# A change to a kernel

A Trainium2 kernel in raw Bass. Each change is traced through the code before it is run; then its result is given, and at the end why.

## The inputs

From the reference program:

~~~python
D_MODEL = 2048
BATCH = 1
SEQ = 512
DEPTH = 2
N_MEM = 256
Q_BLOCK = 128
RMS_EPS = 1e-6
NEG_INF = -1e30
MAX_POS_OFFSET = 1024
S5_WIDTH = 1024
S5_GROUP = 16
S5_GROUPS = S5_WIDTH // S5_GROUP
S5_STATE = 64
S5_DT_MIN = 1e-3
S5_DT_MAX = 1e-1
FOX_HEADS = 8
FOX_HEAD_DIM = 128
FOX_WIDTH = FOX_HEADS * FOX_HEAD_DIM
FOX_FORGET_BIAS = 2.0
MEM_HEADS = 4
MEM_HEAD_DIM = 128
MEM_WIDTH = MEM_HEADS * MEM_HEAD_DIM
MLA_HEADS = 8
MLA_Q_RANK = 512
MLA_KV_RANK = 512
MLA_NOPE = 128
MLA_ROPE = 64
MLA_V = 128
MLA_WIDTH = MLA_HEADS * MLA_V
ROPE_THETA = 10000.0
NSA_HEADS = 8
NSA_KV_GROUPS = 2
NSA_HEAD_DIM = 128
NSA_WIDTH = NSA_HEADS * NSA_HEAD_DIM
NSA_KV = NSA_KV_GROUPS * NSA_HEAD_DIM
NSA_CMP_LEN = 32
NSA_CMP_STRIDE = 16
NSA_CMP_HIDDEN = 256
NSA_SLC_BLOCK = 64
NSA_SLC_TOPK = 16
NSA_WINDOW = 512
FORCE_SCORE = 1e6
T5_BUCKETS = 32
T5_MAX_DIST = 1024
N_EVEN = (DEPTH + 1) // 2
N_ODD = DEPTH // 2
EVEN_IN = sum(EVEN_SPLITS)
ODD_IN = sum(ODD_SPLITS)
~~~

The reference program's inputs, by name, type and shape:

~~~text
x: float32 [1, 512, 2048]
mem: float32 [1, 256, 2048]
positions: int32 [1, 512]
norm_g: float32 [2, 2048]
mem_norm_g: float32 [2048]
final_norm_g: float32 [2048]
t5_table: float32 [32, 8]
w_out: float32 [2, 2560, 2048]
mem_w_kv: float32 [2, 2048, 1024]
even_w_in: float32 [1, 2048, 7176]
s5_lam_re: float32 [1, 64, 64]
s5_lam_im: float32 [1, 64, 64]
s5_log_dt: float32 [1, 64]
s5_b_re: float32 [1, 64, 64, 16]
s5_b_im: float32 [1, 64, 64, 16]
s5_c_re: float32 [1, 64, 16, 64]
s5_c_im: float32 [1, 64, 16, 64]
s5_d: float32 [1, 64, 16]
s5_w_glu: float32 [1, 1024, 1024]
fox_b_f: float32 [1, 8]
odd_w_in: float32 [1, 2048, 6744]
mla_g_cq: float32 [1, 512]
mla_g_ckv: float32 [1, 512]
mla_w_uq: float32 [1, 512, 1536]
mla_w_ukv: float32 [1, 512, 2048]
nsa_cmp_pe: float32 [1, 2, 32, 128]
nsa_cmp_w1: float32 [1, 2, 4096, 256]
nsa_cmp_w2: float32 [1, 2, 256, 128]
~~~

## The kernel

This version passes the check below. Parts that the changes do not touch are left out, as marked.

~~~python
import numpy as np
import math
from contextlib import ExitStack
import concourse.bass as bass
from concourse import mybir
F32 = mybir.dt.float32
F32R = mybir.dt.float32r
I32 = mybir.dt.int32
BF16 = mybir.dt.bfloat16
ACT = mybir.ActivationFunctionType
ALU = mybir.AluOpType
AX = mybir.AxisListType.X
# ... lines 13 to 22 left out
KD = D // P
MIX = 2560
KM = MIX // P
EPS = 1e-6
# ... lines 27 to 29 left out
def const_inputs():
    half = 32
    inv_freq = (np.float32(10000.0) ** (-np.arange(half, dtype=np.float32) / np.float32(half))).astype(np.float32)
# ... lines 33 to 41 left out
def build(nc, a):
    x, mem = a["x"][0], a["mem"][0]
    out = a["out"][0]
    with ExitStack() as ctx:
# ... lines 46 to 63 left out
        S = sb("S", [P, 16384])
# ... lines 65 to 69 left out
        PS = ctx.enter_context(nc.psum_tensor("PS", [P, 8, 512], F32))
# ... lines 71 to 73 left out
        slot_used = sem("slot_used")
        banks_free = sem("banks_free")
        bank_done = sem("bank_done")
        stored = sem("stored")
# ... lines 78 to 91 left out
        count = {"slot": 0, "bank": 0, "done": 0, "stored": 0}
        def job(name, w, k_tiles, chunks, cols=COLS, nf=4, mode="F", n=T, hi=0, lo=16, to_stage=True, parts=None, turned=()):
# ... lines 94 to 99 left out
            if to_stage:
                count["stored"] += chunks
# ... lines 102 to 114 left out
        O1 = job("O1", w_odd, KD, 13, turned=(6,), parts=[(0, 2, 0), (2, 5, 1088), (5, 7, 1088), (7, 8, 2136), (8, 10, -3008), (10, 12, -424), (12, 13, 88)])
        O2 = job("O2", w_odd, KD, 1, cols=88, nf=1)
        UQ = job("UQ", a["mla_w_uq"][0], 4, 3, hi=32, lo=8)
        UKV = job("UKV", a["mla_w_ukv"][0], 4, 4, hi=36, lo=12)
# ... lines 119 to 121 left out
        def sp_slot(sp, j, c, s, n, q, rounds, early, part0):
# ... lines 123 to 125 left out
            if j is O2:
# ... lines 127 to 129 left out
            if j is O1 and isinstance(c, int) and c in (5, 6):
                for half in range(2):
                    sp.dma_start(wraw[:, q, :, 256 * half:256 * half + 256],
                                 j["w"][:, 2 * s:2 * s + 2, ds(3648 + 512 * half + 256 * (c - 5), 256)]).then_inc(w_loaded[q], 16)
# ... lines 134 to 136 left out
        def act_slot(act, j, n, q, rounds, early):
            halves = 0
            if isinstance(n, int):
                pairs = list(range(O1["slot0"] + 5 * O1["spc"], O1["slot0"] + 7 * O1["spc"])) + list(range(O2["slot0"], O2["slot0"] + O2["spc"]))
                halves = len([m for m in pairs if m <= n and m % RAW == n % RAW])
            elif j is O1:
                halves = 2 * O1["spc"] // RAW
            act.wait_ge(w_loaded[q], rounds * 16 + 16 * (1 + halves))
            if not early:
                act.wait_ge(slot_used, n - 3)
            nc.scalar.activation(wsp[:, q, 0, :, 0:j["cols"]], wraw[:, q, :, 0:j["cols"]], ACT.Copy).then_inc(w_hi, 1)
# ... lines 148 to 151 left out
        def pe_part(pe, j, c, s, n, q, free, bank, m0, m1):
            turned = j["mode"] == "T" or (isinstance(c, int) and c in j["turned"])
            nf = j["nf"]
            for m in range(m0, m1):
# ... lines 156 to 178 left out
                if m == 6 * nf - 1:
                    mm.then_inc(slot_used, 1)
        def pe_slot(pe, j, c, s, n, q, free, bank=0):
            pe_part(pe, j, c, s, n, q, free, bank, 0, 6 * j["nf"])
        def chunk_slots(j, c):
            for s in range(j["spc"]):
                base = j["slot0"] + s
# ... lines 186 to 203 left out
        def pe_chunk(pe, j, c, hook=None):
            free, second = pe_free(j, c)
            for s, n, q, r, early in chunk_slots(j, c):
                pe_slot(pe, j, c, s, n, q, free, 4 if second else 0)
                if hook:
                    hook(s)
        def dve_chunk(dve, j, c, hook=None):
            for s, n, q, r, early in chunk_slots(j, c):
                dve_slot(dve, j, n, q)
                if hook:
                    hook(s)
        def act_evac(act, j, c, func=ACT.Copy, scale=1.0):
            if not (isinstance(c, int) and c * 1 + j["stored0"] == 0):
                act.wait_ge(stored, c * 16 + j["stored0"] * 16)
            for f in range(j["nf"]):
                if f < j["nf"] - 1:
                    act.wait_ge(bank_done, c * (j["nf"] - 1) + (j["done0"] + f + 1))
                else:
                    act.wait_ge(slot_used, c * j["spc"] + (j["slot0"] + j["spc"]))
                n = j["n"] if j["mode"] == "F" else COLS
                rows = min(P, j["cols"])
                nc.scalar.activation(stage[0:rows, f, 0:n], PS[0:rows, f, 0:n], func, scale=scale).then_inc(banks_free, 1)
            act_store(act, j, c)
        def act_chunk(act, j, c, pending, hook=None):
            for s, n, q, r, early in chunk_slots(j, c):
                if s == min(3, j["spc"] - 1):
                    pending()
                act_slot(act, j, n, q, r, early)
                if hook:
                    hook(s)
        def store_rows(j, c):
# ... lines 235 to 246 left out
            if name == "O1":
                return rows(yO[ds(c * COLS, COLS), :])
            if name == "UQ":
                return rows(quD[c * COLS:(c + 1) * COLS, :])
            if name == "UKV":
                return rows(kvD[c * COLS:(c + 1) * COLS, :])
            return {"E2": yE[7168:7176, :], "O2": yO[6656:6744, :]}[name]
        def act_store(act, j, c):
# ... lines 255 to 257 left out
            act.dma_start(store_rows(j, c), src).then_inc(stored, 16)
# ... lines 259 to 283 left out
        def act_root(act, v):
            act.wait_ge(rms_step, 5 * v["k"] + 1)
            nc.scalar.activation(small[:, 8:8 + v["tiles"]], small[:, 4:4 + v["tiles"]], ACT.Sqrt).then_inc(rms_sqrt, 1)
        def act_tile(act, v, k):
# ... lines 288 to 290 left out
            nc.scalar.activation(normed(v, k, False), PS[:, 4 + k % 4, 0:v["tiles"] * P], ACT.Copy,
# ... lines 292 to 300 left out
        def dve_var(dve, v):
            t = v["tiles"]
            dve.wait_ge(sq_done, [2, 6, 22, 38][v["k"]])
            if v["k"] >= 2:
                nc.vector.tensor_reduce(small[:, 0:4], sqp[:, :, :], AX, ALU.add).then_inc(sq_sum, 1)
                dve.wait_ge(sq_sum, v["k"] - 1)
            nc.vector.tensor_scalar(small[:, 4:4 + t], small[:, 0:t], 1.0 / D, EPS, ALU.mult, ALU.add).then_inc(rms_step, 1)
        def dve_rms(dve, v):
            t = v["tiles"]
            ssq, var, root, r0, r1, r = (small[:, 4 * i:4 * i + t] for i in range(6))
            dve.wait_ge(rms_sqrt, v["k"] + 1)
            nc.vector.reciprocal(r0, root).then_inc(rms_step, 1)
# ... lines 313 to 315 left out
            nc.vector.tensor_tensor(r1, r1, var, ALU.mult).then_inc(rms_step, 1)
            dve.wait_ge(rms_step, 5 * v["k"] + 4)
            nc.vector.tensor_scalar(r1, r1, -0.5, 1.5, ALU.mult, ALU.add).then_inc(rms_step, 1)
# ... lines 319 to 323 left out
        def dve_tile(dve, v, k):
            if k == 0 and v["k"] == 0:
                dve.wait_ge(gains_in, 48)
            if k == 8 and v["k"] == 1:
                dve.wait_ge(slot_used, E0["slot0"])
# ... lines 329 to 454 left out
        def pool_prep(pool):
            k = [0]
            pool.wait_ge(prep_in, 16 * 9)
            def ts(o, i, s1, s2, o1=ALU.mult, o2=ALU.add):
# ... lines 459 to 465 left out
            def exp_parts(xx, kk, rr, q, two, twoi, t):
# ... lines 467 to 469 left out
                tt(rr, xx, t, ALU.add)
                ts(t, kk, 2.12194440e-4, None, ALU.mult, ALU.bypass)
                tt(rr, rr, t, ALU.add)
                ts(kk, kk, -127.0, 127.0, ALU.max, ALU.min)
                ts(twoi, kk, 127.0, 8388608.0, ALU.add, ALU.mult)
# ... lines 475 to 483 left out
            tt(t_(5, 2), t_(5, 2), t_(20, 2), ALU.add)
# ... lines 485 to 491 left out
            tt(t_(9), t_(9), t_(6), ALU.add)
            ts(t_(10), t_(9), 1.0, None, ALU.add, ALU.bypass)
            ts(t_(3), t_(8), 1.0 / TWO_PI, MAGIC)
            ts(t_(3), t_(3), MAGIC, None, ALU.subtract, ALU.bypass)
            for cst in (C1, C2, C3):
                ts(t_(6), t_(3), -cst, None, ALU.mult, ALU.bypass)
                tt(t_(8), t_(8), t_(6), ALU.add)
# ... lines 499 to 506 left out
            tt(t_(14), t_(14), t_(6), ALU.add)
# ... lines 508 to 512 left out
            ts(t_(18), t_(17), 1.0, None, ALU.add, ALU.bypass)
            tt(t_(18), t_(18), t_(9))
            tt(t_(18), t_(18), t_(17), ALU.add)
# ... lines 516 to 518 left out
            tt(t_(3), t_(3), t_(4), ALU.add)
# ... lines 520 to 524 left out
            ts(t_(16), t_(18), 1.0, None, ALU.add, ALU.bypass)
# ... lines 526 to 535 left out
        def dve_prep_den(dve):
            dve.wait_ge(prep, prep_den_n)
            nc.vector.reciprocal(pt[0:32, 19, :], pt[0:32, 14, :]).then_inc(prep_den, 1)
# ... lines 539 to 551 left out
        def act_prep(act, s):
            if s == 5:
                act.wait_ge(prepT, 1)
                nc.scalar.activation(prm, PS[:, 4, 0:256].rearrange("p (k j) -> p k j", k=8), ACT.Copy).then_inc(prepE, 1)
            if s == 7:
                act.wait_ge(prepT, 2)
                for i in range(2):
                    for h in range(2):
                        for e in range(2):
                            src = PS[e * 64:e * 64 + 64, 4 + 2 * i + h, :].rearrange("p (j k c) -> p j k c", j=16, k=2)[:, :, e, :]
                            nc.scalar.activation(ct[e * 64:e * 64 + 64, i, 16 * h:16 * h + 16, :], src, ACT.Copy).then_inc(prepE, 1)
        def pool_cprime(pool):
# ... lines 564 to 576 left out
            nc.gpsimd.tensor_tensor(u2, u2, u3, ALU.add).then_inc(cprime, 1)
# ... lines 578 to 581 left out
        def pool_powers(pool):
# ... lines 583 to 600 left out
            for n in (1, 2, 4):
# ... lines 602 to 609 left out
                tt(pw[:, 1, dst, :], pw[:, 1, dst, :], tmp, ALU.add)
# ... lines 611 to 624 left out
        def pool_s5_u(pool, m):
            pool.wait_ge(stored, 16 * (E0["stored0"] + 1 + m // 4))
# ... lines 627 to 649 left out
        def dve_f(dve, m):
# ... lines 651 to 661 left out
            nc.vector.tensor_scalar(fS, fS, MAGIC, None, ALU.add).then_inc(f_step, 1)
# ... lines 663 to 669 left out
            nc.vector.tensor_tensor(fS, fS, gS, ALU.add).then_inc(f_step, 1)
# ... lines 671 to 680 left out
        def dve_product(dve, step, n, out, cr, ci, k0, sign):
# ... lines 682 to 689 left out
            nc.vector.tensor_tensor(out[:, 0], out[:, 0], tmp[0], ALU.subtract if sign > 0 else ALU.add).then_inc(step, 1)
            dve.wait_ge(step, 6 * n + 4)
            if sign > 0:
                nc.vector.tensor_tensor(out[:, 1], out[:, 1], tmp[1], ALU.add).then_inc(step, 1)
# ... lines 694 to 707 left out
        def dve_k(dve, m):
# ... lines 709 to 713 left out
            nc.vector.tensor_tensor(KS[96:128, :, :], src[96:128, :, :], dD[:, 8 * m:8 * m + 8, :], ALU.add).then_inc(k_ev, 1)
        def dve_r(dve, m):
# ... lines 716 to 726 left out
            nc.vector.tensor_tensor(R2[:, 0], A2[:, 0], B2[:, 1], ALU.add).then_inc(r_step, 1)
            nc.vector.tensor_tensor(R2[:, 1], A2[:, 1], B2[:, 0], ALU.subtract).then_inc(r_step, 1)
            dve.wait_ge(r_step, n + 4)
            nc.vector.tensor_tensor_scan(RS, magS, RS, 0.0, ALU.mult, ALU.add).then_inc(r_step, 1)
# ... lines 731 to 737 left out
            nc.vector.tensor_tensor(stS[:, 1, :, 1:65], A2[:, 1], B2[:, 0], ALU.add).then_inc(r_step, 1)
# ... lines 739 to 762 left out
        def act_u(act, m):
            act.wait_ge(u_in, 16 * (m + 1))
            act.wait_ge(*((set_pe, 3 * m - 1) if m else (cprime, 7)))
            nc.scalar.activation(Ug.rearrange("p g (s c) -> p s g c", s=8), Un.rearrange("p s (g c) -> p s g c", g=8), ACT.Copy).then_inc(set_ev, 1)
        def act_set(act, m):
# ... lines 768 to 770 left out
            for i in range(2):
                nc.scalar.activation(WT[:, i], PS[:, 4 + i, :].rearrange("p (j q) -> p j q", j=4), ACT.Copy).then_inc(set_ev, 1)
# ... lines 773 to 775 left out
            nc.scalar.activation(US, PS[:, 6, :].rearrange("p (g n) -> p g n", g=8), ACT.Copy).then_inc(set_ev, 1)
# ... lines 777 to 782 left out
        def act_x(act, m):
# ... lines 784 to 786 left out
            for e in range(2):
                q = slice(e * 64, e * 64 + 64)
                src = PS[q, 4:6, :].rearrange("p i (j e n) -> p i j e n", j=4, e=2)[:, :, :, e, :]
                nc.scalar.activation(BU[q, :, :, :], src, ACT.Copy).then_inc(x_ev, 1)
        def pe_y(pe, m, half):
            if half == 0:
# ... lines 793 to 796 left out
            for j_ in (2 * half, 2 * half + 1):
# ... lines 798 to 806 left out
        def act_y(act, m, half):
            act.wait_ge(y_pe, 4 * m + 3 + half)
            if m:
                act.wait_ge(yt_pe, m)
            nc.scalar.activation(Yn.rearrange("p t (j e c) -> p j t e c", j=4, e=2)[:, :, :, half, :],
                                 PS[0:64, 6 + half, :].rearrange("p (j t c) -> p j t c", j=4, t=8), ACT.Copy).then_inc(yn_ev, 1)
# ... lines 813 to 819 left out
        def act_yt(act, m):
# ... lines 821 to 823 left out
            nc.scalar.activation(yT.rearrange("p (n t) -> p t n", t=8), PS[:, 4, :].rearrange("p (t n) -> p t n", t=8), ACT.Copy).then_inc(y_ev, 1)
# ... lines 825 to 877 left out
        def act_z(act, s):
            if s in (1, 3):
# ... lines 880 to 882 left out
                nc.scalar.activation(zS[:, k:k + 4, :], zS[:, k:k + 4, :], ACT.Gelu_apprx_tanh).then_inc(gelu_ok, 1)
            if s in (4, 5):
                k = 4 * (s - 4)
                nc.scalar.activation(gsS[:, k:k + 4, :], gsS[:, k:k + 4, :], ACT.Silu).then_inc(gelu_ok, 1)
            if s in (6, 7):
# ... lines 888 to 890 left out
                nc.scalar.activation(A[:, 32 + k:36 + k, :], zS[:, k:k + 4, :], ACT.Copy).then_inc(zhi_ok, 1)
        def dve_z(dve):
            dve.wait_ge(slot_used, GLU["slot0"])
# ... lines 894 to 899 left out
        def act_glu(act, c):
            act.wait_ge(slot_used, GLU["slot0"] + 4 * (c + 1))
# ... lines 902 to 926 left out
        def dve_forget(dve):
            dve.wait_ge(fin_, 32)
            nc.vector.tensor_scalar(mnS, flS, fb, 0.0, ALU.add, ALU.min).then_inc(fch2, 1)
# ... lines 930 to 933 left out
            nc.vector.tensor_tensor_scan(mnS, one_sb[0:8, 0:1].broadcast_to([8, T]), mnS, 0.0, ALU.mult, ALU.add).then_inc(fch2, 1)
# ... lines 935 to 938 left out
        def dve_out(dve, j, c, h0):
            for t in range(4):
                dve.wait_ge(slot_used, j["slot0"] + j["spc"] * (c + 1))
# ... lines 942 to 944 left out
                nc.vector.tensor_tensor(dst, PS[:, 4 * (c % 2) + t, :], dst, ALU.add).then_inc(banks_free, 1)
# ... lines 946 to 953 left out
        a_sc, a_mx, a_ex, a_rc, a_nr, a_tr, a_ev, a_pv = [sem(f"att_{n}") for n in (
            "scores", "max", "exp", "reciprocal", "normed", "turned", "turned_out", "values")]
        a_fin0, a_fin1, a_fin = [sem(f"att_{n}") for n in ("gated", "head_high", "head_low")]
        a_ld, a_vld, a_gl = [[sem(f"att_{n}{r}") for r in range(2)] for n in ("qk_in", "v_in", "gate_in")]
        class Att:
            def __init__(self, name, upp, units, tile0, n_heads, base, n_in, in_off, vt, scale):
# ... lines 960 to 980 left out
                self.ld, self.gl = a_ld, a_gl
# ... lines 982 to 996 left out
        def pe_scores(pe, t, b, x):
# ... lines 998 to 1000 left out
            if x % t.uph == 0:
                pe.wait_ge(t.ld[r], b * t.ld_inc + (t.ld_inc * (1 - t.b0) + t.ld0))
            wait(pe, t.ex, b, t.upp, x - 3)
            u["score"](pe, bank, r, b, x)
        def dve_max(dve, t, b, x):
# ... lines 1006 to 1011 left out
            if u["bias"]:
                nc.vector.tensor_tensor_reduce(bank, bank, u["bias"]((x // t.uph) % 2)[:, 0:w], -1.0, 3e38, ALU.add, ALU.min,
# ... lines 1014 to 1024 left out
        def dve_recip(dve, t, b, x):
# ... lines 1026 to 1028 left out
            nc.vector.reciprocal(stats[:, 12 + c:13 + c], stats[:, 8 + c:9 + c]).then_inc(t.rc, 1)
# ... lines 1030 to 1045 left out
        def act_turned(act, t, b, x):
# ... lines 1047 to 1050 left out
            nc.scalar.activation(t.pt[x % 2][:, 0:n], PS[:, TB[x % 2], 0:n], ACT.Copy).then_inc(t.ev, 1)
# ... lines 1052 to 1080 left out
        def act_vt(act, t, b, x):
# ... lines 1082 to 1086 left out
            nc.scalar.activation(t.v[r][:, k, :, :], PS[:, OB[r], :].rearrange("p (j d) -> p j d", j=4), ACT.Copy).then_inc(t.vte, 1)
# ... lines 1088 to 1100 left out
        def run_pairs(eng, t, body, unrolled=False):
# ... lines 1102 to 1105 left out
            else:
                with eng.Fori(t.b0 + 1, t.b0 + t.pairs) as b:
# ... lines 1108 to 1150 left out
        def pool_att(pool, t, load):
# ... lines 1152 to 1154 left out
            def one(b, h):
                if t is MLA and h == 0 and b is not t.b0:
# ... lines 1157 to 1166 left out
                gate = load(pool, num(b, 2, h - 2 * t.b0), h % 2, t.ld[h % 2])
                if t is MLA and h == 1:
# ... lines 1169 to 1173 left out
            with pool.Fori(t.b0 + 1, t.b0 + t.pairs) as b:
                for h in range(2):
                    one(b, h)
            if t is MLA:
# ... lines 1178 to 1184 left out
        INV_SQ = 128.0 ** -0.5
# ... lines 1186 to 1216 left out
        def seq_fill(pe, t, m0, m1):
            j = t.fill
            while m0 < m1:
                slot = m0 // 24
                c, s = slot // j["spc"], slot % j["spc"]
                n = j["slot0"] + slot
# ... lines 1223 to 1227 left out
        def seq_split(eng, slot_fn, t, slots):
            j = t.fill
            for slot in slots:
                n = j["slot0"] + slot
# ... lines 1232 to 1243 left out
        def seq_scores(pe, t, x):
            u, U = t.units[x], t.u0 + x
            if u["k"] == 0:
                pe.wait_ge(a_ld[u["r"]], t.ld0[0] + u["ld"])
# ... lines 1248 to 1288 left out
        def seq_resid_load(act, t, c):
            act.wait_ge(stored, 16 * (t.fill["stored0"] + c))
            act.dma_start(stage[:, :, :], t.resid[:, c * COLS:(c + 1) * COLS].rearrange("(f p) d -> p f d", p=P)).then_inc(resid_in, 16)
        def seq_turned(act, t, x):
# ... lines 1293 to 1297 left out
            nc.scalar.activation(seqT[x % 2][:, 0:n], PS[:, 6, 0:n], ACT.Copy).then_inc(a_ev, 1)
# ... lines 1299 to 1319 left out
        def seq_add(dve, t, c):
            j = t.fill
            dve.wait_ge(resid_in, 16 * (4 * t.l + c + 1))
            for f in range(4):
                if f < 3:
                    dve.wait_ge(bank_done, 3 * c + j["done0"] + f + 1)
                else:
                    dve.wait_ge(slot_used, j["slot0"] + 4 * (c + 1))
                nc.vector.tensor_tensor(stage[:, f, :], PS[:, f, :], stage[:, f, :], ALU.add).then_inc(banks_free, 1)
        def seq_max(dve, t, x):
# ... lines 1330 to 1335 left out
            if u["bias"] is not None:
                nc.vector.tensor_tensor_reduce(bank, bank, u["bias"], -1.0, 3e38, ALU.add, ALU.min, accum_out=top).then_inc(a_mx, 1)
            else:
                nc.vector.tensor_reduce(top, bank, AX, ALU.max, negate=True).then_inc(a_mx, 1)
        def seq_norm(dve, t, x):
# ... lines 1341 to 1345 left out
            nc.vector.reciprocal(stats[:, 12 + c:13 + c], stats[:, 8 + c:9 + c]).then_inc(a_rc, 1)
# ... lines 1347 to 1399 left out
        def head_units(H, units, **head):
            ld, vld = head.pop("ld"), head.pop("vld")
            out_ = []
            for k, u in enumerate(units):
                out_.append(dict(u, H=H, r=H % 2, k=k, ld=ld, vld=vld, vn=head["vn"], **{n: head[n] for n in ("out_gate", "gate_rows", "load_qk", "load_v")}))
            return out_
        def fox_head(h):
# ... lines 1407 to 1420 left out
            return head_units(h, [dict(i=i, w=(i + 1) * P, nb=i + 1, score=score(i), v=lambda j_: seqV[r][:, 0, j_, :], bias=cumB[r][:, 0:(i + 1) * P],
                                       gate=None, first=True, last=True) for i in ORDER], ld=32 * (h // 2 + 1), vld=16 * (h // 2 + 1), vn=1,
                              out_gate=g, gate_rows=yE[5120 + h * P:5248 + h * P, :], load_qk=load_qk, load_v=load_v)
        def mem_head(l, h, y, q_row, g_row, ld0, vld0):
# ... lines 1425 to 1437 left out
            return head_units(H, [dict(i=i, w=NMEM, nb=2, score=score(i), v=lambda j_: v[:, j_, :], bias=None, gate=None, first=True, last=True)
                                  for i in ORDER], ld=ld0 + 32 * (h // 2 + 1), vld=vld0 + 16 * (h // 2 + 1), vn=1,
# ... lines 1440 to 1451 left out
        const_in, const_ok = sem("const_in"), sem("const_ok")
# ... lines 1453 to 1534 left out
        def act_t5_row(act, n):
# ... lines 1536 to 1540 left out
            nc.scalar.activation(rowS[n % 2][:, 0:w], bank[:, 0:w], ACT.Copy).then_inc(t5_row, 1)
            nc.scalar.activation(rowS[n % 2][:, w:w + w // 16 - 1], bank[:, 31:w:16], ACT.Copy).then_inc(t5_row, 1)
# ... lines 1543 to 1550 left out
        cS = S[:, 11264:15360].rearrange("p (k t) -> p k t", k=8)
        sqS = [S[:, 15360 + 512 * r:15872 + 512 * r] for r in range(2)]
        rrS = [PS[:, 6 + r, :] for r in range(2)]
        w2S = S[:, 4096:4608].rearrange("p (k h d) -> p k h d", k=2, h=2)
        hcS = S[:, 4608:4864].rearrange("p (k h n) -> p k h n", k=2, h=2)
        vcS = S[:, 15936:16192].rearrange("p (g d) -> p g d", g=2)
        kcS = S[:, 15872:15936].rearrange("p (g n) -> p g n", g=2)
        c_in, cmp_in, w1_in, w1_used, x_ok = sem("c_in"), sem("cmp_in"), [sem(f"w1_in{r}") for r in range(2)], sem("w1_used"), sem("x_ok")
        sq_ok, ss_pe, rr_step, rr_root, cn_step, cn_ok = [sem(n) for n in ("sq_ok", "ss_pe", "rr_step", "rr_root", "cn_step", "cn_ok")]
        cmp_g, w2_in, cmp2_pe, cmp2_ok, cmp_out = [sem(n) for n in ("cmp_g", "w2_in", "cmp2_pe", "cmp2_ok", "cmp_out")]
        def pool_c(pool):
            pool.wait_ge(stored, 16 * (O1["stored0"] + 2))
            for k in range(2):
                pool.dma_start(cS[:, 4 * k:4 * k + 4, :], yO[512 * k:512 * k + 512, :].rearrange("(f p) t -> p f t", p=P)).then_inc(c_in, 16)
# ... lines 1565 to 1570 stand in the diff
            if n >= 2:
                pool.wait_ge(w1_used, n - 1)
            r0 = (n % 4) * 1024
            pool.dma_start(w1S[n % 2], a["nsa_cmp_w1"][0][n // 4, r0:r0 + 1024, :].rearrange("(l d) h -> d l h", d=P)).then_inc(w1_in[n % 2], 16)
        def pool_w2(pool):
            pool.wait_ge(x_ok, 4)
            nc.gpsimd.memset(vcS, 0.0).then_inc(const_ok, 1)
            pool.dma_start(w2S, a["nsa_cmp_w2"][0].rearrange("k (h q) d -> q k h d", q=P)).then_inc(w2_in, 16)
        def pool_cmp_out(pool):
            pool.wait_ge(cmp2_ok, 3)
            pool.dma_start(cmpD[:, :, 0:NPAD].rearrange("g p n -> p g n"), kcS).then_inc(cmp_out, 16)
            pool.dma_start(cmpD[:, :, NPAD:].rearrange("g p d -> p g d"), vcS).then_inc(cmp_out, 16)
        def dve_x(dve):
            dve.wait_ge(cmp_in, 32)
            for k in range(2):
                raw, pe_ = rawS[k], pec[:, k, :]
                rv = bass.AP(tensor=raw.tensor, offset=raw.offset, ap=[raw.ap[0], [512, 2], [16, 31], [1, 32]])
# ... lines 1588 to 1620 stand in the diff
            nc.vector.tensor_copy(kcS, PS[:, 4, 0:64].rearrange("p (g n) -> p g n", g=2)).then_inc(cmp2_ok, 1)
            dve.wait_ge(const_ok, 13)
            for g in range(2):
                nc.vector.tensor_copy(vcS[0:NPAD, g, :], PS[0:NPAD, 5, g * P:g * P + P]).then_inc(cmp2_ok, 1)
        def act_c(act, s):
            if 2 <= s < 6:
                if s == 2:
                    act.wait_ge(c_in, 32)
                for k in (2 * s - 4, 2 * s - 3):
# ... lines 1630 to 1646 stand in the diff
                    pe.wait_ge(t5_row, 64)
# ... lines 1648 to 1654 stand in the diff
                    continue
                if n == 0:
                    pe.wait_ge(x_ok, 4)
                if n == 4:
                    pe.wait_ge(rr_step, 12)
                pe.wait_ge(w1_in[n % 2], 16 * (n // 2 + 1))
                k = n // 4
                for l in range(8 * (n % 4), 8 * (n % 4) + 8):
                    for h in range(2):
                        mm = nc.tensor.matmul(PS[:, 4 + 2 * k + h, 0:64].rearrange("p (g n) -> p g n", g=2),
                                              w1S[n % 2][:, l % 8, h * P:h * P + P], XS[k][:, :, :, l], start=(l == 0), stop=(l == 31))
                mm.then_inc(w1_used, 1)
        def pe_c2(pe):
            pe.wait_ge(cmp_g, 4)
            pe.wait_ge(w2_in, 16)
            for h in range(2):
                mm = nc.tensor.matmul(PS[:, 4, 0:64], w2S[:, 0, h, :], hcS[:, 0, h, :], start=(h == 0), stop=(h == 1))
            mm.then_inc(cmp2_pe, 1)
            for g in range(2):
                for h in range(2):
                    mm = nc.tensor.matmul(PS[0:NPAD, 5, g * P:g * P + P], hcS[:, 1, h, g * NPAD:g * NPAD + NPAD], w2S[:, 1, h, :],
                                          start=(h == 0), stop=(h == 1))
            mm.then_inc(cmp2_pe, 1)
        def mla_score(i):
            def score(pe, bank, r, b, x):
                w = (i + 1) * P
                q, k = MLA.inp[r][0], MLA.inp[r][1]
                nc.tensor.matmul(bank[:, 0:w], q[:, i * P:i * P + P], k[:, 0:w], start=True, stop=False)
                if x % 4 == 0:
                    pe.wait_ge(rope_ok, num(b, 2, x // 4 + 3 - 2 * MLA.b0))
                half = slice(64 * r, 64 * r + 64)
                nc.tensor.matmul(bank[:, 0:w], qrS[half, i * P:i * P + P], krS[half, 0:w], start=False, stop=False)
                causal_mask(bank, w).then_inc(MLA.sc, 1)
            return score
        MLA = Att("mla", 8, blocks(mla_score, lambda r, j_: MLA.v[r][:, 0, j_, :]), 0, 8, 0, 4, 5120, (2,), 192.0 ** -0.5)
        MLA.ld_inc = 32
        qrS, krS = s_tile(10240), s_tile(11264)
        MLA.inp[0] = [s_tile(10752), s_tile(12288), s_tile(13312), s_tile(9216)]
# ... lines 1693 to 1703 left out
        def pool_rope_start(pool):
            pool.wait_ge(cn_ok, 8)
            pool.dma_start(posrI, a["positions"].broadcast_to([P, T])).then_inc(rope_in, 16)
            pool_rotary(pool, lambda e, o, n: yO[6656 + o:6656 + o + n, :], kr_in)
        def dve_rope(dve):
# ... lines 1709 to 1716 left out
            step(nc.vector.tensor_scalar(turnS, angS, 1.0 / TWO_PI, MAGIC, ALU.mult, ALU.add))
            step(nc.vector.tensor_scalar(turnS, turnS, MAGIC, None, ALU.subtract))
            for cst in (C1, C2, C3):
                step(nc.vector.scalar_tensor_tensor(angS, turnS, -cst, angS, ALU.mult, ALU.add))
# ... lines 1721 to 1734 left out
        def pool_sum(pool, dst, e):
            half = slice(64 * e, 64 * e + 64)
            nc.gpsimd.tensor_tensor(dst[half, :], qa[half, :], qb[half, :], ALU.add).then_inc(rope_ok, 1)
# ... lines 1738 to 1744 left out
        def mla_qkv(pool, h, r, s_):
            if r == 0:
                kv = S[:, 12288:14336].rearrange("p (s e t) -> p s e t", s=2, e=2)[:, :, 0, :]
            else:
                kv = S[:, 7680:8704].rearrange("p (s t) -> p s t", s=2)
            pool.dma_start(MLA.inp[r][0], quD[ds(h * 192, P), :]).then_inc(s_, 16)
            pool.dma_start(kv, kvD[ds(h * 256, 2 * P), :].rearrange("(s p) t -> p s t", s=2)).then_inc(s_, 16)
        def mla_load(pool, h, r, s_):
            static = isinstance(h, int)
            if not static:
                mla_qkv(pool, h, r, s_)
# ... lines 1756 to 1767 left out
        def nsa_head(h):
# ... lines 1769 to 1796 left out
            return head_units(h, units, ld=80 * (h // 2 + 1), vld=48 * (h // 2 + 1), vn=3, out_gate=nsaG[r],
                              gate_rows=yO[5120 + h * P:5248 + h * P, :], load_qk=load_qk, load_v=load_v)
        SEQ1 = Seq(1, [u for h in range(8) for u in nsa_head(h)] + [u for h in range(4) for u in mem_head(1, h, yO, 3584, 6144, 320, 192)], OUT1A, h1D, 2)
        def pe_nsa_gates(pe):
            pe.wait_ge(glog_in, 16)
            for i in range(4):
                mm = nc.tensor.transpose(PS[:, 6, i * 24:i * 24 + 24], gateL[:, i * P:i * P + P], ident[0:24, 0:24])
            mm.then_inc(glog_pe, 1)
        def act_nsa_gates(act):
            act.wait_ge(glog_pe, 1)
            nc.scalar.activation(gtmS[:, :, :], PS[:, 6, 0:96].rearrange("p (i c) -> p i c", i=4), ACT.Sigmoid).then_inc(glog_ok, 1)
# ... lines 1808 to 1818 left out
        def _(sp):
            for t in range(2):
                sp.dma_start(hrows[:, t, :], mem[t * P:(t + 1) * P, :]).then_inc(mem_in, 16)
            for j in plan:
                for c0, c1, _ in j["parts"]:
                    if j["spc"] % RAW == 0 and c1 - c0 > 2:
                        sp_chunk(sp, j, c0)
                        with sp.Fori(c0 + 1, c1) as c:
# ... lines 1827 to 1831 left out
        def _(pool):
# ... lines 1833 to 1861 left out
            pool.wait_ge(stored, 16 * (E1["stored0"] + 2))
# ... lines 1863 to 1865 left out
            pool.wait_ge(stored, 16 * E2["stored0"])
            pool.dma_start(fb, a["fox_b_f"][0].rearrange("(h a) -> h a", a=1)).then_inc(fin_, 16)
            pool.wait_ge(stored, 16 * (E2["stored0"] + 1))
            pool.dma_start(flS, yE[7168:7176, :]).then_inc(fin_, 16)
            pool.wait_ge(cum_ok, 1)
            pool.dma_start(cumD, cumS).then_inc(cum_out, 16)
            pool.wait_ge(cum_out, 16)
            pool.wait_ge(zlo_ok, 8)
            pool.wait_ge(zg_ok, 1)
            pool_seq(pool, SEQ0)
            pool.wait_ge(a_fin, 2 + HEADS0)
            pool.wait_ge(stored, 16 * (OUT0A["stored0"] + 4))
            for t in range(TT):
                pool.dma_start(hrows[:, t, :], hA[0][t * P:(t + 1) * P, :]).then_inc(rows_in[t], 16)
            pool.wait_ge(banks_free, OUT0B["bank0"] + 16)
            pool.dma_start(h1D.rearrange("(t p) d -> p t d", p=P), hrows).then_inc(h1_out, 16)
            pool_t5_loads(pool)
# ... lines 1883 to 1915 stand in the diff
            pool.wait_ge(MLA.fin, MLA.done)
            pool_seq(pool, SEQ1, 2)
            pool.wait_ge(a_fin, MLA.done + HEADS0)
            pool.wait_ge(stored, 16 * (OUT1A["stored0"] + 4))
            for t in range(TT):
                pool.dma_start(hrows[:, t, :], hA[1][t * P:(t + 1) * P, :]).then_inc(rows_in[t], 16)
            pool.dma_start(gfS, a["final_norm_g"].rearrange("(a d) -> a d", a=1).broadcast_to([P, D])).then_inc(gf_in, 16)
            for t in range(TT):
                pool.wait_ge(fin_ok, t + 1)
                pool.dma_start(out[t * P:(t + 1) * P, :], hrows[:, t, :]).then_inc(out_sem, 16)
            pool.wait_ge(out_sem, 64)
        @block.scalar
        def _(act):
            act_norm(act, NORMS[0])
            pend = lambda: None
            for n_, j in enumerate(plan[:4]):
                act_chunk(act, j, 0, pend, lambda s: act_early(act, n_, s))
                pend = lambda j=j: act_evac(act, j, 0)
                if n_ == 2:
                    act_prep_sin(act)
            act_chunk(act, E0, 0, pend, lambda s: act_early(act, 4, s))
            act_chunk(act, E0, 1, lambda: act_evac(act, E0, 0), lambda s: act_prep(act, s))
            act_chunk(act, E1, 0, lambda: act_evac(act, E0, 1), lambda s: act_u(act, 0) if s == 6 else None)
            for m in range(10):
                act_chunk(act, E1, m + (S5C - 2), lambda: act_evac(act, E1, m + (S5C - 3), ACT.Silu if m in (8, 9) else ACT.Copy, INV_SQ if m in (2, 3) else 1.0), act_s5(act, m))
            act_chunk(act, E1, 11, lambda: act_evac(act, E1, 10, ACT.Copy, INV_SQ), lambda s: act_z(act, s))
            act_chunk(act, E2, 0, lambda: act_evac(act, E1, 11, ACT.Silu))
            act_chunk(act, GLU, 0, lambda: act_evac(act, E2, 0))
            act_chunk(act, GLU, 1, lambda: None)
            act_forget(act)
            act_glu(act, 0)
            seq_split(act, lambda e, n, q, r: act_slot(e, OUT0A, n, q, r, False), SEQ0, range(4))
            act_glu(act, 1)
            act_seq(act, SEQ0)
            for c in range(4):
                act_chunk(act, OUT0B, c, lambda: None, lambda s: act_square_part(act, NORMS[2], c - 1) if c and s == 4 else None)
            act_square_part(act, NORMS[2], 3)
            act_norm(act, NORMS[2])
# ... lines 1954 to 1965 stand in the diff
                act_chunk(act, UQ, c, lambda: act_evac(act, UQ, c - 1, ACT.Copy, MLA.scale))
            act_chunk(act, UKV, 0, lambda: act_evac(act, UQ, 2, ACT.Copy, MLA.scale))
# ... lines 1968 to 1976 stand in the diff
            for c in range(4):
                act_chunk(act, OUT1B, c, lambda: None, lambda s: act_square_part(act, NORMS[3], c - 1) if c and s == 4 else None)
            act_square_part(act, NORMS[3], 3)
            act_norm(act, NORMS[3])
        @block.tensor
        def _(pe):
            pe.wait_ge(ident_ok, 6)
            pe_norm(pe, NORMS[0])
            pe.wait_ge(nt_lo, KD)
            for j in plan[:4]:
                pe_chunk(pe, j, 0, lambda s: pe_early(pe, plan.index(j), s))
            pe.wait_ge(nt_lo, KD + 8)
            pe_chunk(pe, E0, 0, lambda s: pe_early(pe, 4, s))
            pe_chunk(pe, E0, 1, lambda s: pe_prep(pe, s))
            pe_chunk(pe, E1, 0)
            for m in range(9):
                pe_chunk(pe, E1, m + (S5C - 2), pe_s5(pe, m))
            with pe.Fori(10, E1["chunks"]) as c:
                pe_chunk(pe, E1, c)
            pe_chunk(pe, E2, 0)
            pe.wait_ge(zlo_ok, 2)
            pe_chunk(pe, GLU, 0, lambda s: pe.wait_ge(zlo_ok, 2 * s + 4) if s < 3 else None)
            pe_chunk(pe, GLU, 1)
            pe.wait_ge(banks_free, GLU["bank0"] + 4)
            pe.wait_ge(mask_ok, 2)
            pe_seq(pe, SEQ0)
            pe.wait_ge(a_fin, 2 + HEADS0)
            for c in range(4):
                pe_chunk(pe, OUT0B, c)
            pe_norm(pe, NORMS[2])
            pe.wait_ge(nt_lo, 3 * KD)
# ... lines 2008 to 2025 stand in the diff
            pe_att(pe, MLA)
            pe.wait_ge(MLA.fin, MLA.done)
            pe_seq(pe, SEQ1)
            pe.wait_ge(a_fin, MLA.done + HEADS0)
            for c in range(4):
                pe_chunk(pe, OUT1B, c)
        @block.vector
        def _(dve):
            dve.wait_ge(ident_ok, 6)
            nc.vector.tensor_copy(identR[:, :], ident[:, :]).then_inc(mask_ok, 1)
            nc.vector.tensor_copy(masknegR[:, :], maskneg[:, :]).then_inc(mask_ok, 1)
            dve_norm(dve, NORMS[0])
            for n_, j in enumerate(plan[:4]):
                dve_chunk(dve, j, 0, lambda s: dve_early(dve, n_, s))
                if n_ == 2:
                    dve_prep_den(dve)
            dve_chunk(dve, E0, 0, lambda s: dve_early(dve, 4, s))
            dve_chunk(dve, E0, 1)
            dve_chunk(dve, E1, 0, lambda s: dve_bp(dve, 0) if s == 4 else None)
            for m in range(9):
                dve_chunk(dve, E1, m + (S5C - 2), dve_s5(dve, m))
            with dve.Fori(10, E1["chunks"]) as c:
                dve_chunk(dve, E1, c)
            dve_chunk(dve, E2, 0, lambda s: dve_zg(dve) if s == 3 else None)
            dve_z(dve)
            dve_chunk(dve, GLU, 0)
            dve_chunk(dve, GLU, 1)
            dve_forget(dve)
            split0 = lambda e, n, q, r: dve_slot(e, OUT0A, n, q)
            dve_glu(dve, 0)
            seq_split(dve, split0, SEQ0, (0, 1))
            dve_glu(dve, 1)
            seq_split(dve, split0, SEQ0, (2, 3))
            dve_att_start(dve)
            dve_seq(dve, SEQ0)
            for c in range(4):
                dve_chunk(dve, OUT0B, c, lambda s: dve_out(dve, OUT0B, c - 1, 16) if c and s == 2 else None)
            dve_out(dve, OUT0B, 3, 16)
            dve_norm(dve, NORMS[2])
            dve_chunk(dve, O1, 0)
# ... lines 2066 to 2087 stand in the diff
                nc.vector.memset(seqP[r], 0.0).then_inc(p_zero, 1)
            dve.wait_ge(glog_ok, 1)
            nc.vector.tensor_tensor(gtmS[:, 0, 0:24:3], gtmS[:, 0, 0:24:3], cm01[:, 0:1].broadcast_to([P, 8]), ALU.mult).then_inc(p_zero, 1)
            dve.wait_ge(p_zero, 5)
            dve_seq(dve, SEQ1)
            for c in range(4):
                dve_chunk(dve, OUT1B, c, lambda s: dve_out(dve, OUT1B, c - 1, 32) if c and s == 2 else None)
            dve_out(dve, OUT1B, 3, 32)
            dve_final(dve)
_INS = ["x", "mem", "positions", "norm_g", "mem_norm_g", "final_norm_g", "t5_table", "w_out", "mem_w_kv", "even_w_in",
        "s5_lam_re", "s5_lam_im", "s5_log_dt", "s5_b_re", "s5_b_im", "s5_c_re", "s5_c_im", "s5_d", "s5_w_glu", "fox_b_f",
        "odd_w_in", "mla_g_cq", "mla_g_ckv", "mla_w_uq", "mla_w_ukv", "nsa_cmp_pe", "nsa_cmp_w1", "nsa_cmp_w2"]
def kernel(**inputs):
    import concourse.bacc as _bacc
# ... lines 2102 to 2112 left out
~~~

## The check

Each version is built for the chip and then run in the instruction-level simulator with its race detector on. The run must end, and the outputs must be finite and agree with the reference within bounds. A version can fail by a data race, a semaphore race, a deadlock, NaN or inf, wrong values, a read of memory that it has not written, or a refusal by the build. The simulator fills memory that was never written with NaN and refuses most reads of bytes that still belong to an earlier tile. The race detector takes semaphore waits and drains, with what follows from them, as order. Queue order serves between TensorE's matmuls and transposes, except in the row-tile case below; on another engine it does not order a compute instruction's write after an earlier compute instruction's read, whatever the distance. It also counts as data races, when nothing orders them, two engines on one PSUM bank and 32-partition quadrant, reads included; two matmuls from different row tiles of one tiling mode into one bank and quadrant; and two Pool instructions in which different Q7 cores both read or both write the same 16 partitions, the cores being counted from each operand's start partition. A wait on an engine's compute instruction covers its earlier compute instructions. Most reads of SBUF or PSUM bytes last written under another tensor's name are refused, padding included.

## Change 1, to the kernel above

~~~diff
--- before.py
+++ after.py
@@ -1565,6 +1565,7 @@
         def pool_cmp(pool):
             for r in range(2):
                 pool.wait_ge(t5_out[r], 16 * 16)
+            pool.wait_ge(stored, 16 * (O1["stored0"] + 5))
             for k in range(2):
                 pool.dma_start(rawS[k], yO[2048 + 256 * k:2304 + 256 * k, :].rearrange("(g p) t -> p g t", p=P)).then_inc(cmp_in, 16)
         def pool_w1(pool, n):
@@ -1588,33 +1589,32 @@
                 pv = bass.AP(tensor=pe_.tensor, offset=pe_.offset, ap=[pe_.ap[0], [0, 2], [0, 31], [1, 32]])
                 nc.vector.tensor_tensor(XS[k][:, :, 0:31, :], rv, pv, ALU.add).then_inc(x_ok, 1)
                 nc.vector.memset(XS[k][:, :, 31, :], 0.0).then_inc(x_ok, 1)
-        def dve_c(dve):
-            for k in range(2):
-                var, r = rrS[k], sqS[k]
-                n0 = 6 * k
-                dve.wait_ge(ss_pe, 8)
-                nc.vector.tensor_scalar(var, var, 1.0 / 512, EPS, ALU.mult, ALU.add).then_inc(rr_step, 1)
-                dve.wait_ge(rr_root, k + 1)
-                nc.vector.reciprocal(r, r).then_inc(rr_step, 1)
-                dve.wait_ge(rr_step, n0 + 2)
-                nc.vector.tensor_tensor(var, var, r, ALU.mult).then_inc(rr_step, 1)
-                dve.wait_ge(rr_step, n0 + 3)
-                nc.vector.tensor_tensor(var, var, r, ALU.mult).then_inc(rr_step, 1)
-                dve.wait_ge(rr_step, n0 + 4)
-                nc.vector.tensor_scalar(var, var, -0.5, 1.5, ALU.mult, ALU.add).then_inc(rr_step, 1)
-                dve.wait_ge(rr_step, n0 + 5)
-                nc.vector.tensor_tensor(r, r, var, ALU.mult).then_inc(rr_step, 1)
-            dve.wait_ge(rr_step, 12)
+        def dve_c(dve, k):
+            var, r = rrS[k], sqS[k]
+            n0 = 6 * k
+            dve.wait_ge(ss_pe, 8)
+            nc.vector.tensor_scalar(var, var, 1.0 / 512, EPS, ALU.mult, ALU.add).then_inc(rr_step, 1)
+            dve.wait_ge(rr_root, k + 1)
+            nc.vector.reciprocal(r, r).then_inc(rr_step, 1)
+            dve.wait_ge(rr_step, n0 + 2)
+            nc.vector.tensor_tensor(var, var, r, ALU.mult).then_inc(rr_step, 1)
+            dve.wait_ge(rr_step, n0 + 3)
+            nc.vector.tensor_tensor(var, var, r, ALU.mult).then_inc(rr_step, 1)
+            dve.wait_ge(rr_step, n0 + 4)
+            nc.vector.tensor_scalar(var, var, -0.5, 1.5, ALU.mult, ALU.add).then_inc(rr_step, 1)
+            dve.wait_ge(rr_step, n0 + 5)
+            nc.vector.tensor_tensor(r, r, var, ALU.mult).then_inc(rr_step, 1)
         def dve_cn(dve, half):
+            dve.wait_ge(rr_step, 6 * half + 6)
             for k in range(4 * half, 4 * half + 4):
                 v = cS[:, k, :]
                 nc.vector.scalar_tensor_tensor(v, v, cols[:, 8 + k:9 + k], sqS[k // 4], ALU.mult, ALU.mult).then_inc(cn_step, 1)
                 dve.wait_ge(cn_step, 2 * k + 1)
                 nc.vector.tensor_copy(A[:, 32 + k, :], v).then_inc(cn_step, 1)
-        def dve_cn_low(dve, half):
-            dve.wait_ge(slot_used, UQ["slot0"])
-            dve.wait_ge(cn_step, 8 * half + 8)
-            for k in range(4 * half, 4 * half + 4):
+        def dve_cn_low(dve, i):
+            dve.wait_ge(slot_used, O2["slot0"] + 5 + i)
+            for k in (2 * i, 2 * i + 1):
+                dve.wait_ge(cn_step, 2 * k + 2)
                 nc.vector.tensor_tensor(A[:, 8 + k, :], cS[:, k, :], A[:, 32 + k, :].bitcast(F32), ALU.subtract).then_inc(cn_ok, 1)
         def dve_c2(dve):
             dve.wait_ge(cmp2_pe, 2)
@@ -1630,17 +1630,35 @@
                     if k >= 2:
                         act.wait_ge(ss_pe, k - 1)
                     nc.scalar.activation(sqS[k % 2], cS[:, k, :], ACT.Square).then_inc(sq_ok, 1)
-        def act_c_root(act):
-            for k in range(2):
-                act.wait_ge(rr_step, 6 * k + 1)
-                nc.scalar.activation(sqS[k], rrS[k], ACT.Sqrt).then_inc(rr_root, 1)
-        def act_c2(act):
-            for k in range(2):
-                act.wait_ge(w1_used, 4 * k + 4)
-                if k == 0:
-                    act.wait_ge(x_ok, 4)
-                for h in range(2):
-                    nc.scalar.activation(hcS[:, k, h, :], PS[:, 4 + 2 * k + h, 0:64], ACT.Gelu_apprx_tanh).then_inc(cmp_g, 1)
+        def act_c_root(act, k):
+            act.wait_ge(rr_step, 6 * k + 1)
+            nc.scalar.activation(sqS[k], rrS[k], ACT.Sqrt).then_inc(rr_root, 1)
+        def act_c2(act, k):
+            act.wait_ge(w1_used, 4 * k + 4)
+            if k == 0:
+                act.wait_ge(x_ok, 4)
+            for h in range(2):
+                nc.scalar.activation(hcS[:, k, h, :], PS[:, 4 + 2 * k + h, 0:64], ACT.Gelu_apprx_tanh).then_inc(cmp_g, 1)
+        def act_late(act, c, s):
+            if c == 6:
+                act_c(act, s)
+            if c == 7 and s in (2, 6):
+                act_c_root(act, s // 4)
+            if (c, s) in ((11, 0), (12, 3)):
+                act_c2(act, c - 11)
+        def dve_late(dve, c, s):
+            if (c, s) == (6, 6):
+                dve_x(dve)
+            if c == 7 and s in (2, 6):
+                dve_c(dve, s // 4)
+            if c == 8 and s in (1, 5):
+                dve_cn(dve, s // 4)
+        def pe_late(pe, c, s):
+            if c == 6:
+                pe_c(pe, s)
+            pe_w1(pe, 8 * (c - 8) + s)
+            if (c, s) == (12, 6):
+                pe_c2(pe)
         def pe_c(pe, s):
             if 2 <= s < 6:
                 if s == 2:
@@ -1648,7 +1666,7 @@
                 for k in (2 * s - 4, 2 * s - 3):
                     pe.wait_ge(sq_ok, k + 1)
                     nc.tensor.matmul(PS[:, 6 + k // 4, :], ones[:, :], sqS[k % 2], start=(k % 4 == 0), stop=(k % 4 == 3)).then_inc(ss_pe, 1)
-        W1_AT = (3, 5, 6, 8, 9, 11, 12, 13)
+        W1_AT = (2, 6, 10, 14, 18, 22, 26, 30)
         def pe_w1(pe, at):
             for n, g in enumerate(W1_AT):
                 if g != at:
@@ -1883,33 +1901,29 @@
             for n in range(32):
                 pool_t5_out(pool, n)
             pool_c(pool)
-            pool.wait_ge(stored, 16 * (O2["stored0"] + 1))
             pool_cmp(pool)
             pool_w1(pool, 0)
             pool_w1(pool, 1)
             pool_w2(pool)
-            pool_w1(pool, 2)
+            for n in range(2, 8):
+                pool_w1(pool, n)
+            pool_cmp_out(pool)
+            pool.wait_ge(stored, 16 * (O2["stored0"] + 1))
             pool_rope_start(pool)
-            pool_w1(pool, 3)
-            pool_w1(pool, 4)
-            pool_w1(pool, 5)
-            pool_w1(pool, 6)
             pool.wait_ge(kr_in, 96)
             pool.wait_ge(rope_t, 9)
             pool.dma_start(gateL, yO[6720:6744, :]).then_inc(glog_in, 16)
             pool_turn(pool, 0)
             pool_sum(pool, krS, 0)
             pool_sum(pool, krS, 1)
-            pool_w1(pool, 7)
             pool.wait_ge(stored, 16 * (UKV["stored0"] + 1))
             pool_rotary_load(pool, 0)
             pool_rotary_turn(pool, 0)
             pool_sum(pool, qrS, 0)
             mla_qkv(pool, 0, 0, MLA.ld[0])
             pool.wait_ge(w1_used, 8)
+            mla_qkv(pool, 1, 1, MLA.ld[1])
             pool.wait_ge(stored, 16 * OUT1A["stored0"])
-            mla_qkv(pool, 1, 1, MLA.ld[1])
-            pool_cmp_out(pool)
             pool_att(pool, MLA, mla_load)
             pool.wait_ge(slot_used, OUT1A["slot0"])
             pool_seq(pool, SEQ1, 1)
@@ -1954,12 +1968,8 @@
             act_chunk(act, O1, 0, lambda: None)
             for c in range(1, 6):
                 act_chunk(act, O1, c, lambda: act_evac(act, O1, c - 1, ACT.Copy, INV_SQ if c in (3, 4) else 1.0), lambda s: act_t5_row(act, 8 * c + s - 13) if 0 <= 8 * c + s - 13 < 32 else None)
-            for c in range(6, 9):
-                act_chunk(act, O1, c, lambda: act_evac(act, O1, c - 1, ACT.Copy, INV_SQ if c == 8 else 1.0))
-            with act.Fori(9, 12) as c:
-                act_chunk(act, O1, c, lambda: act_evac(act, O1, c - 1, ACT.Silu))
-            act_chunk(act, O1, 12, lambda: act_evac(act, O1, 11, ACT.Silu), lambda s: act_c(act, s))
-            act_c_root(act)
+            for c in range(6, 13):
+                act_chunk(act, O1, c, lambda: act_evac(act, O1, c - 1, ACT.Silu if c >= 9 else ACT.Copy, INV_SQ if c == 8 else 1.0), lambda s: act_late(act, c, s))
             act_chunk(act, O2, 0, lambda: act_evac(act, O1, 12, ACT.Silu))
             act_chunk(act, UQ, 0, lambda: act_evac(act, O2, 0))
             for c in range(1, 3):
@@ -1968,9 +1978,9 @@
             act_rope(act)
             for c in range(1, 4):
                 act_chunk(act, UKV, c, lambda: act_evac(act, UKV, c - 1))
-            act_c2(act)
+                if c == 2:
+                    act_nsa_gates(act)
             act_evac(act, UKV, 3)
-            act_nsa_gates(act)
             seq_split(act, lambda e, n, q, r: act_slot(e, OUT1A, n, q, r, False), SEQ1, range(4))
             act_att(act, MLA)
             act_seq(act, SEQ1)
@@ -2008,18 +2018,16 @@
             pe_chunk(pe, O1, 0)
             for c in range(1, 5):
                 pe_chunk(pe, O1, c, lambda s: pe_t5(pe, 8 * (c - 1) + s))
-            for c in range(5, 12):
-                pe_chunk(pe, O1, c)
-            pe_chunk(pe, O1, 12, lambda s: pe_c(pe, s))
+            for c in range(5, 13):
+                pe_chunk(pe, O1, c, lambda s: pe_late(pe, c, s))
             pe_chunk(pe, O2, 0)
-            pe.wait_ge(cn_ok, 4)
-            for c in range(3):
-                pe_chunk(pe, UQ, c, lambda s: pe_w1(pe, 2 * c + s))
+            pe.wait_ge(cn_ok, 2)
+            pe_chunk(pe, UQ, 0, lambda s: pe.wait_ge(cn_ok, 4) if s == 0 else None)
+            for c in range(1, 3):
+                pe_chunk(pe, UQ, c)
             pe.wait_ge(cn_ok, 8)
             for c in range(4):
-                pe_chunk(pe, UKV, c, lambda s: pe_w1(pe, 6 + 2 * c + s))
-            pe_c2(pe)
-            pe_nsa_gates(pe)
+                pe_chunk(pe, UKV, c, lambda s: pe_nsa_gates(pe) if (c, s) == (1, 1) else None)
             pe.wait_ge(glog_ok, 1)
             pe.wait_ge(banks_free, OUT1A["bank0"])
             pe.wait_ge(cmp2_ok, 3)
@@ -2066,22 +2074,18 @@
             dve_t5_start(dve)
             for c in range(1, 5):
                 dve_chunk(dve, O1, c, lambda s: dve_t5_ind(dve, 8 * (c - 1) + s))
-            with dve.Fori(5, 13) as c:
-                dve_chunk(dve, O1, c)
-            dve_c(dve)
-            dve_chunk(dve, O2, 0, lambda s: dve_cn(dve, 0) if s == 2 else dve_cn(dve, 1) if s == 6 else None)
+            for c in range(5, 13):
+                dve_chunk(dve, O1, c, lambda s: dve_late(dve, c, s))
+            dve_chunk(dve, O2, 0, lambda s: dve_c2(dve) if s == 3 else None)
             dve_cn_low(dve, 0)
-            dve_chunk(dve, UQ, 0)
-            dve_cn_low(dve, 1)
-            dve_chunk(dve, UQ, 1)
-            dve_x(dve)
+            dve_chunk(dve, UQ, 0, lambda s: dve_cn_low(dve, 1 + s))
+            dve_chunk(dve, UQ, 1, lambda s: dve_cn_low(dve, 3) if s == 0 else None)
             dve_chunk(dve, UQ, 2)
             dve_rope(dve)
             for c in range(4):
                 dve_chunk(dve, UKV, c)
                 if c == 1:
                     dve_rope_sign(dve)
-            dve_c2(dve)
             seq_split(dve, lambda e, n, q, r: dve_slot(e, OUT1A, n, q), SEQ1, range(4))
             dve_att(dve, MLA)
             for r in range(4):
~~~

### Trace

1. Hunks in order.
- `pool_cmp`: adds `stored >= 16*(O1.stored0+5)`; loads yO rows 2048..2559 into `rawS`.
- `dve_c` split by k (PSUM banks 6, 7, `sqS`, `rr_step`); `dve_cn` gains a `rr_step` wait; `dve_cn_low` now goes by pairs of tiles (A 8+k, `slot_used`, `cn_ok`).
- `act_c_root` and `act_c2` split by k; new `act_late`, `dve_late`, `pe_late`.
- `W1_AT` becomes 2, 6, ..., 30.
- Pool: all `pool_w1` and `pool_cmp_out` come before the rope; the O2 wait moves later; `mla_qkv(1,1)` moves ahead of the OUT1A wait.
- ACT, PE and DVE: O1 chunks 5 or 6 to 12 unrolled with the hooks; `dve_x` moves to chunk 6, `dve_c2` to O2 slot 3, and the gates to UKV.

2. `pool_cmp` source. O1 rows are `yO[ds(c * COLS, COLS), :]`, and 13 chunks end at row 6656, so COLS is 512. Rows 2048..2559 are chunk 4. Is its store covered? `stored0+5` covers chunks 0..4, so the earlier start reads finished data.

3. Can the chain hang? Chunk 4 is evacuated during ACT chunk 5, slot 3; Pool then loads, and DVE at (6,6) passes `cmp_in >= 32`. PE runs `pe_c` in chunk 6, slots 2..5, giving `ss_pe` 8. DVE (7,2) issues the first `rr_step`, ACT (7,2) waits for 1 and gives `rr_root` 1, and DVE goes on. At slot 6 the same occurs with `rr_step` 7 and `rr_root` 2. No cycle shows.

4. W1 placement. `pe_w1(pe, 8 * (c - 8) + s)`: for c=5 the argument is -24..-17 and matches nothing. c=8 gives n=0 at s=2 and n=1 at s=6; c=9 gives 2, 3; c=10 gives 4, 5; c=11 gives 6, 7. ACT (11,0) waits `w1_used >= 4`, reached at PE (9,6). ACT (12,3) waits 8, reached at PE (11,6). PE (12,6) waits `cmp_g >= 4`, given at ACT (12,3). Progress holds. `w1_used` for n=2 waits 1, for n=7 waits 6, so the two `w1S` slots alternate properly.

5. PSUM banks. `pe_w1` uses 4, 5 for k=0 and 6, 7 for k=1. Do the latter meet `rrS`? n=4 waits `rr_step >= 12`, after the last read of `var`. O1's evacuation in `act_evac` reads banks 0..3. The start flag is given once per bank for each h. In `pe_c2` the two g groups in bank 5 follow one another, each finished before the next `start`, so the cleared bits do no damage.

6. A tiles. `dve_cn` writes A 32..39 during chunk 8; O1 defaults to hi=0, lo=16, hence tiles 0..31. No overlap. `dve_cn_low(i)` writes A 8+2i and 9+2i, and waits `O2.slot0+5+i`, i.e. O2 slot 4+i finished. If slot s reads tiles 2s, 2s+1 (the weight load is `2 * s:2 * s + 2`), that is the needed slot. The low copies use 8..15. PE waits `cn_ok` 2 before UQ slot 0 and 4 after it; that fits two tiles a slot.

7. Now the S region, because `dve_x` moved. `sqS[1]` is S columns 15360+512 .. 15872+512 = 15872..16383. `kcS` is 15872..15935 and `vcS` is 15936..16191. Both lie inside `sqS[1]`. Who writes `vcS` first? `pool_w2`:
`pool.wait_ge(x_ok, 4)` then `nc.gpsimd.memset(vcS, 0.0).then_inc(const_ok, 1)`.
Before the change `dve_x` followed both `dve_cn` halves, `dve_cn_low(1)` and UQ chunk 1, so `x_ok` 4 implied that `sqS[1]` was finished with. After it, `x_ok` reaches 4 at DVE (6,6), one chunk before `sqS[1]` gets its root.

8. Follow the memset forward. Pool reaches it after `pool_w1(pool, 0)` and `pool_w1(pool, 1)`, neither of which waits on `w1_used` (only `n >= 2` does). So it can start right after (6,6). Meanwhile:
- ACT (7,6): `nc.scalar.activation(sqS[1], rrS[1], ACT.Sqrt)` writes 15872..16383, waiting only on `rr_step >= 7`.
- DVE (7,6): `reciprocal(r, r)`, the products with `r`, and the final `tensor_tensor(r, r, var)` wait on `rr_root` and `rr_step`.
- DVE (8,5): `scalar_tensor_tensor(..., sqS[k // 4], ...)` reads `sqS[1]` for k=4..7.
Does any semaphore come from Pool after the memset and before these? The memset's own increment is `const_ok`, awaited as 13 only in `dve_c2` at O2. The later Pool DMA `w2_in` is awaited in `pe_c2` at (12,6). The `w1_in` of n=2 is awaited at PE (9,2), after chunk 8. In the other direction Pool waits on no `rr_step` or `cn_step` before the memset. Neither order is forced between the memset and the Sqrt write.

9. Could an earlier edge cover the Sqrt? `x_ok` orders DVE (6,6) before the memset, but the ACT and DVE accesses at (7,6) come after that point on the other branch. Both are writers of one region of S, so it is a plain write-write conflict. If the memset is early, the Sqrt overwrites its zeros and then `vcS` rows beyond those `dve_c2` copies hold stale roots; if late, the norm is zeroed. Either way the detector meets the unordered pair.

10. Remaining places. `kcS` is written by `dve_c2` at O2 slot 3, after `dve_cn(1)` at chunk 8 on the same queue, whose instructions were awaited for k=4..6 by `cn_step`, and for k=7 by `cn_step >= 15`. The moved `mla_qkv(1,1)` reads kvD rows 256..511, chunk 0 of UKV, and quD rows 192..319, chunk 0 of UQ; `UKV.stored0+1` covers both. The locations of `rawS`, `XS` and `w1S` are left out, so they are not judged.

11. Weighing: the chain of waits ends and sources are ready, so neither a hang nor an early refusal is expected. The fault met first is the Pool memset of `vcS` (S 15936..16191) against ACT's Sqrt and DVE's steps on `sqS[1]` (15872..16383), unordered on every schedule. A data race is forecast.

Verdict before the run: it fails with a data race (chance of passing: 4 in 100).

### Result

The version failed with a data race.

~~~text
RaceCondition: Single-core race (core 0)
WRITE(S) without proper synchronization with prior op READ(S) which is PE instruction #7184, but this WRITE is only synchronized with PE instructions through #7158.
Prior Instruction I-13061 :  PE Matmult wait:S[sq_ok]>=8 out=[dt.float32@PS_set+3584:[[4096, 128], [1, 512]]] in=[dt.float32@S_set+15872:[[16384, 128], [1, 512]], dt.float32@ones_set:[[128, 128], [1, 128]]] start_tensor_calc=False stop_tensor_calc=True tile_size=(128, 128) tile_position=(0, 0)  update:S[ss_pe]++1
Current Instruction I-1594 :  PL Memset wait:S[x_ok]>=4 out=[dt.float32@S_set+15936:[[16384, 128], [1, 256]]] mode=Const constant=0  update:S[const_ok]++1
~~~

## Trying a fix

Steps 7 to 9 found this memset. The message names its earlier reader: I-13061, `pe_c`'s matmul on `sqS[1]` (S+15872), against I-1594 at S+15936, waiting only for `x_ok>=4`. `pool_w2` must wait for `sqS[1]`'s last reader; `cn_step` 16 also covers root and products.

~~~diff
--- before.py
+++ after.py
@@ -1576,4 +1576,5 @@
         def pool_w2(pool):
             pool.wait_ge(x_ok, 4)
+            pool.wait_ge(cn_step, 16)
             nc.gpsimd.memset(vcS, 0.0).then_inc(const_ok, 1)
             pool.dma_start(w2S, a["nsa_cmp_w2"][0].rearrange("k (h q) d -> q k h d", q=P)).then_inc(w2_in, 16)
~~~

DVE reaches `cn_step` 16 at (8,5), after `ss_pe` 8, `rr_root` 2 and the k=7 product, so the memset follows every use of `sqS[1]`. PE next needs Pool's `w1_in` for n=2 at (9,2), so no cycle arises, and 16 is the final count. Left-out overlays of S, met by the earlier `mla_qkv(pool, 1, 1, MLA.ld[1])`, could still hide a race; that is the main remaining risk. Chance of passing: 74 in 100.

The patched version passed the check.

The run confirms that the wait removes the reported pair and that the chain still ends; the patched version was not run on a chip. The wait cures the fault. Count 15 would cover the last read of `sqS[1]`. Given up is overlap: the `w2S` and n=2 weight loads now also wait for DVE (8,5). Clearing `vcS` after the later `pool_w1` calls is another place, untested. The forecast's risk over overlays guessed at left-out lines.

## Why change 1 failed

The deciding rule comes from the code (overlapping columns with no wait between their users) and, for independent engines, from the architecture page of the Trainium skill, which calls unsynced concurrent access to the same memory a real hazard. Before the change, `dve_cn_low(dve, 1)` waited for `cn_step` 16 ahead of `dve_x`, so `x_ok` 4 carried that order to Pool. A chip could lose squares or norm factors to zeros; not run.

The trace in hindsight. The forecast of a data race was right. Steps 7 and 8 decided it: the overlap of `vcS` with `sqS[1]`, and `x_ok` 4 arriving at (6,6). Step 8 left out the k=7 matmul of `pe_c`, which reads `sqS[1]` in chunk 6.

Step 11 is false in "The fault met first is the Pool memset of `vcS` (S 15936..16191) against ACT's Sqrt": the message pairs the memset with a PE read. The missing wait is the same.

The passing run of the patched version settles that the waits of steps 3 and 4 end. The W1 order, the low tiles and the earlier `mla_qkv` also stand in it, though no run tested them alone. Step 6 rested on a guess about which tiles a slot reads, and step 10 left `rawS`, `XS` and `w1S` unjudged.

To carry over. When a producer moves earlier, list every wait that used its semaphore as a stand-in for "this scratch is finished", and check the aliased columns against all engines that may still read or write them, the tensor engine's operands included.
